# A change to a kernel

A Trainium2 kernel in raw Bass. Each change is traced through the code before it is run; then its result is given, and at the end why.

## The inputs

From the reference program:

~~~python
D_MODEL = 1024
BATCH = 1
SEQ = 1024
DEPTH = 2
DEC_BATCH = 8
DEC_SEQ = 4
PAST_LEN = 2048
PAGE_SIZE = 128
N_A = DEPTH // 2
N_B = DEPTH - N_A
POOL_WINDOWS = (2, 4, 8, 16)
N_POOL_GROUPS = len(POOL_WINDOWS)
W_A = 2 * D_MODEL
GW = W_A // N_POOL_GROUPS
POOL_BUF = max(POOL_WINDOWS) - 1
HEAD_DIM = 64
N_HEADS = D_MODEL // HEAD_DIM
W_B = N_HEADS * HEAD_DIM
Q_BLOCK = 128
EPS = 1e-6
NEG = -1e30
F_BIAS_CENTER = 3.0
kernel_name = 'yoco_pool_forgetting_attention_step'
_drawn_inputs = setup_inputs
def setup_inputs(seed: int = 0) -> dict:
    key = jax.random.key(seed)
    ks = jax.random.split(key, 24)
    f32 = jnp.float32
    n_pages = PAST_LEN // PAGE_SIZE
    n_used = DEC_BATCH * n_pages
    n_phys = n_used + n_used // 4
    nrm = lambda k, s, sc: jax.random.normal(k, s, f32) * sc
    page_table = jax.random.permutation(ks[0], n_phys)[:n_used].reshape(DEC_BATCH, n_pages).astype(jnp.int32)
    kv_w = jnp.concatenate([
        nrm(ks[1], (D_MODEL, 2 * W_B), D_MODEL ** -0.5),
        nrm(ks[2], (D_MODEL, N_HEADS), 0.1 * D_MODEL ** -0.5)], axis=1)
    return {
        'x_prompt': nrm(ks[3], (BATCH, SEQ, D_MODEL), 1.0),
        'x_sample': nrm(ks[4], (DEC_BATCH, DEC_SEQ, D_MODEL), 1.0),
        'state_pool': nrm(ks[5], (N_A, DEC_BATCH, POOL_BUF, W_A), 1.0),
        'cache_k': nrm(ks[6], (n_phys, PAGE_SIZE, N_HEADS, HEAD_DIM), 1.0),
        'cache_v': nrm(ks[7], (n_phys, PAGE_SIZE, N_HEADS, HEAD_DIM), 1.0),
        'cache_logf': jax.nn.log_sigmoid(F_BIAS_CENTER + nrm(ks[8], (n_phys, PAGE_SIZE, N_HEADS), 0.5)),
        'page_table': page_table,
        'c_prompt': nrm(ks[9], (BATCH, D_MODEL), 1.0),
        'c_sample': nrm(ks[10], (DEC_BATCH, D_MODEL), 1.0),
        'ada_w': nrm(ks[11], (DEPTH, D_MODEL, 3 * D_MODEL), 0.5 * D_MODEL ** -0.5),
        'ada_b': nrm(ks[12], (DEPTH, 3 * D_MODEL), 0.02),
        'pre_g': 1.0 + nrm(ks[13], (DEPTH, D_MODEL), 0.05),
        'post_g': 1.0 + nrm(ks[14], (DEPTH, D_MODEL), 0.05),
        'a_in_w': nrm(ks[15], (N_A, D_MODEL, 2 * W_A), D_MODEL ** -0.5),
        'a_grp_w': nrm(ks[16], (N_A, N_POOL_GROUPS, GW, GW), GW ** -0.5),
        'a_scale': 1.0 + nrm(ks[17], (N_A, W_A), 0.1),
        'a_out_w': nrm(ks[18], (N_A, W_A, D_MODEL), W_A ** -0.5),
        'kv_g': 1.0 + nrm(ks[19], (D_MODEL,), 0.05),
        'kv_w': kv_w,
        'f_b': F_BIAS_CENTER + nrm(ks[20], (N_HEADS,), 0.5),
        'b_in_w': nrm(ks[21], (N_B, D_MODEL, 2 * W_B), D_MODEL ** -0.5),
        'b_out_w': nrm(ks[22], (N_B, W_B, D_MODEL), W_B ** -0.5),
    }
def setup_inputs(seed=0):
    import zlib
    import numpy as np
    out = dict(_drawn_inputs(seed))
    spreads = {}
    factors = {'cache_logf': 3.233, 'post_g': 2.787}
    for name, (base, spread) in spreads.items():
        noise = np.random.default_rng([zlib.crc32(name.encode()), seed]).standard_normal(out[name].shape)
        drawn = base * np.exp(spread * noise) if base else spread * noise
        out[name] = __import__('jax').numpy.asarray(drawn.astype(out[name].dtype))
    for name, factor in factors.items():
        out[name] = (out[name] * factor).astype(out[name].dtype)
    return out
~~~

## The kernel

This version passes the check below. Parts that the changes do not touch are left out, as marked.

~~~python
from contextlib import ExitStack
import concourse.bass as bass
from concourse import mybir
ALU = mybir.AluOpType
ACT = mybir.ActivationFunctionType
AX_X = mybir.AxisListType.X
F32 = mybir.dt.float32
F32R = mybir.dt.float32r
I32 = mybir.dt.int32
P = 128
D = 1024
KD = D // P
SEQ = 1024
QB = SEQ // P
NB = 8
NT = 4
NS = NB * NT
T = SEQ + NS
TT = QB + 1
NCH = 3
CH = T // NCH
W_A = 2 * D
KA = W_A // P
WINDOWS = (2, 4, 8, 16)
NG = len(WINDOWS)
GT = KA // NG
HIST = max(WINDOWS) - 1
SEG = HIST + NT
UW = HIST + SEQ + NB * SEG
NCOND = 1 + NB
NH = 16
HD = 64
NP = NH // 2
# ... lines 34 to 37 left out
EPS = 1e-6
NEG = -1e30
BANK = 512
RAW = 2
SPL = 2
# ... lines 43 to 48 stand in the diff
def stream_weights(sp, w, jobs):
    for j, src in enumerate(jobs):
        stream_weight(sp, w, j, src)
def stream_weight(sp, w, j, src):
    if j >= RAW:
        sp.wait_ge(w["split"], j - RAW + 1)
    sp.dma_start(w["raw"][:, j % RAW, 0:src.shape[1], 0:src.shape[2]], src).then_inc(
        w["landed"][j % RAW], 16)
def split_first_high(act, w, src):
    kt = src.shape[1]
    act.wait_ge(w["landed"][0], 16)
    act.copy(w["hi"][:, 0, 0:kt, :], w["raw"][:, 0, 0:kt, :]).then_inc(w["hi_ready"], 1)
def split_first_low(dve, w, src):
    kt = src.shape[1]
    dve.wait_ge(w["hi_ready"], 1)
    dve.tensor_tensor(w["lo"][:, 0, 0:kt, :], w["raw"][:, 0, 0:kt, :], w["hi"][:, 0, 0:kt, :].bitcast(F32),
                      ALU.subtract).then_inc(w["split"], 1)
def split_weights(pool, w, jobs):
    pool.wait_ge(w["split"], 1)
    for j, src in enumerate(jobs):
        if j == 0:
            continue
        kt = src.shape[1]
        raw, hi, lo = (w[n][:, j % r, 0:kt, :] for n, r in (("raw", RAW), ("hi", SPL), ("lo", SPL)))
        pool.wait_ge(w["landed"][j % RAW], 16 * (j // RAW + 1))
        if j >= SPL:
            pool.wait_ge(w["used"], j - SPL + 1)
# ... lines 76 to 81 stand in the diff
    for k in range(kt):
        if moving_ready is not None:
            pe.wait_ge(moving_ready, k0 + k + 1)
        for s, (wt, act) in enumerate(((hi, act_hi), (hi, act_lo), (lo, act_hi))):
# ... lines 86 to 93 left out
def build(nc, x_prompt, x_sample, state_pool, cache_k, cache_v, cache_logf, page_table, c_prompt,
# ... lines 95 to 99 left out
    base = (nc.sbuf_base + 31) // 32 * 32
    top = nc.sbuf_usable_end // 32 * 32
    size = {F32: 4, F32R: 4, I32: 4}
    class Arena:
        def __init__(self, at):
            self.at = at
        def take(self, name, shape, dt=F32):
            n = size[dt]
            for d in shape[1:]:
                n *= d
            t = nc.alloc_sbuf_tensor_at(name, shape, dt, offset=self.at)
            self.at = (self.at + n + 31) // 32 * 32
            assert self.at <= top, (name, self.at - top)
            return t
    stage_sems = []
    def sem(name):
        stage_sems.append(nc.alloc_semaphore(name))
        return stage_sems[-1]
# ... lines 118 to 121 left out
    def end_stage():
        nc.clear_and_free_semaphores(list(stage_sems))
        stage_sems.clear()
        nc.all_engine_barrier()
    def scratch(name, shape):
        return nc.dram_tensor(name, shape, F32, kind="Internal").ap()
    gate_d = scratch("gate_d", (2, NCOND, D))
# ... lines 129 to 136 left out
    x_p = x_prompt.rearrange("a (t p) d -> p (a t) d", p=P)
    x_s = x_sample.rearrange("b t d -> (b t) d")
# ... lines 139 to 146 left out
    def w_tiles(mat, k0, kt, n0, n):
        return mat[k0 * P:(k0 + kt) * P, n0:n0 + n].rearrange("(k p) n -> p k n", p=P)
    keep = Arena(base)
    ident = keep.take("ident", [P, P])
    modA = keep.take("modA", [P, 2, KD, NCOND])
    modB = keep.take("modB", [P, 2, KD, NCOND])
    kvg = keep.take("kvg", [P, KD])
    asc = keep.take("asc", [P, KA])
# ... lines 155 to 158 left out
    act_at = keep.at
    actH = keep.take("actH", [P, KA, T], F32R)
    actL_at = keep.at
    actL = keep.take("actL", [P, KA, T], F32R)
    free = keep.at
# ... lines 164 to 167 left out
    ps = ctx.enter_context(nc.psum_tensor("ps", [P, 8, BANK], F32))
    acc = [ps[:, 0:3, :], ps[:, 3:6, :]]
# ... lines 170 to 174 left out
            "landed": [sem(f"w_landed_{tag}{i}") for i in range(RAW)],
            "hi_ready": sem(f"w_hi_ready_{tag}"),
            "split": sem(f"w_split_{tag}"),
            "used": sem(f"w_used_{tag}"),
        }
    def chainer(name):
        s, n = sem(name), [0]
        def link(eng, ins):
            n[0] += 1
            ins.then_inc(s, 1)
            eng.wait_ge(s, n[0])
        return link
# ... lines 187 to 196 stand in the diff
            self.full = sem(f"full_{tag}")
            self.rounds = [(g, k) for g in range(QB // 4) for k in range(KD)]
        def parts(self, lo, hi):
            nt = len(self.targets)
            for n in range(lo, hi):
# ... lines 202 to 204 left out
        def pe(self, pe, x_tok, x_ready, x_count, lo=0, hi=None):
            nt, hi = len(self.targets), len(self.rounds) if hi is None else hi
            for n in range(lo, hi):
                g, k = self.rounds[n]
                pe.wait_ge(x_ready, x_count(4 * g + 3))
# ... lines 210 to 216 stand in the diff
            if hi < n:
                return
# ... lines 219 to 225 stand in the diff
            for m, k0, A, B, g, k, n in self.parts(0, len(self.rounds)):
                act.wait_ge(self.full, m + 1)
                act.copy(actH[:, k0 + k, g * BANK:(g + 1) * BANK], self.tmp[:, m % self.TMP, :]).then_inc(self.high, 1)
        def low_part(self, eng, m, k0, g, k):
            cols = slice(g * BANK, (g + 1) * BANK)
            eng.wait_ge(self.high, m + 1)
            eng.tensor_tensor(actL[:, k0 + k, cols], self.tmp[:, m % self.TMP, :],
                              actH[:, k0 + k, cols].bitcast(F32), ALU.subtract).then_inc(self.low[m % 2], 1)
        def pool(self, pool, lo=0, hi=None):
            for m, k0, A, B, g, k, n in self.parts(lo, len(self.rounds) if hi is None else hi):
                if m % 2:
                    self.low_part(pool, m, k0, g, k)
        def dve(self, dve, link, lo=0, hi=None):
            tmp, hi = self.tmp, len(self.rounds) if hi is None else hi
# ... lines 240 to 246 stand in the diff
                    ins = dve.tensor_scalar(t, src, A[:, k, 0:1], B[:, k, 0:1], ALU.mult, ALU.add)
                else:
                    ins = dve.tensor_scalar(t, src, A[:, k:k + 1], None, ALU.mult)
                ins.then_inc(self.full, 1)
# ... lines 251 to 255 left out
            self.low_part(dve, m - 2, *every[m - 2])
            dve.wait_ge(self.low[0], m // 2)
# ... lines 258 to 264 stand in the diff
                v = t.rearrange("p (k b t) -> p k b t", k=KD, b=NB)
                s4 = src.rearrange("p (k b t) -> p k b t", k=KD, b=NB)
                for k in range(KD):
                    if B is not None:
                        bc = A[:, k, 1:NCOND].unsqueeze(2).broadcast_to([P, NB, NT])
                        ins = dve.tensor_tensor(v[:, k], s4[:, k], bc, ALU.mult)
                    else:
                        ins = dve.tensor_scalar(v[:, k], s4[:, k], A[:, k:k + 1], None, ALU.mult)
                link(dve, ins)
                if B is not None:
                    for k in range(KD):
                        bc = B[:, k, 1:NCOND].unsqueeze(2).broadcast_to([P, NB, NT])
                        ins = dve.tensor_tensor(v[:, k], v[:, k], bc, ALU.add)
# ... lines 278 to 449 stand in the diff
            c0 = gr * GT * P
            for i in range(GT):
                jobs.append(w_tiles(a_in_w[0], 0, KD, c0 + i * P, P))
                kinds.append(("u", gr, i))
            for i0 in range(0, GT, 2):
                for i in (i0, i0 + 1):
                    jobs.append(w_tiles(a_in_w[0], 0, KD, W_A + c0 + i * P, P))
                    kinds.append(("z", gr, i))
# ... lines 458 to 517 stand in the diff
                    if j >= 2:
                        act.wait_ge(s_pout[j % 2], 32 * (j // 2))
                    act.copy(po_p[:, j % 2], ps[0:HIST, 7, 0:P]).then_inc(s_pkfree, 1)
                    act.copy(po_s[:, j % 2], ps[0:NB * HIST, 7, P:2 * P]).then_inc(s_pkfree, 1)
                    act.wait_ge(s_pkfree, 2 * (j + 1))
                    c = slice(j * P, (j + 1) * P)
                    act.dma_start(pool_prompt[0, 0, :, c], po_p[:, j % 2]).then_inc(s_pout[j % 2], 16)
                    act.dma_start(pool_sample[0].rearrange("b r c -> (b r) c")[:, c],
                                  po_s[:, j % 2]).then_inc(s_pout[j % 2], 16)
# ... lines 527 to 529 left out
                for n, (kind, gr, i) in enumerate(kinds):
                    j = gr * GT + i
                    A = acc[n % 2]
# ... lines 533 to 536 left out
                    if kind == "u":
# ... lines 538 to 547 left out
                        act.copy(actH[:, PH + i, :], pooled[:, :]).then_inc(s_ph, 1)
                        late_u.append(j)
                    else:
                        if j >= 2:
                            act.wait_ge(s_g, j - 1)
                        act.activation(as_thirds(sz[:, j % 2]), thirds(A), ACT.Silu).then_inc(s_sz, 1)
                    while late_u and (late_u[0] < j or kind != "u"):
# ... lines 555 to 568 stand in the diff
                    j = gr * GT + i
# ... lines 570 to 578 stand in the diff
                        while step < size_w:
                            lo = 2 * step - 1
                            link(dve, dve.tensor_tensor(win[:, at, lo:UW], src[:, lo:UW], src[:, lo - step:UW - step], ALU.add))
                            src, ws, at, step = win[:, at], W_s[at], 1 - at, 2 * step
# ... lines 583 to 601 left out
                        dve.tensor_tensor(actL[:, PH + i, :], pooled[:, :], actH[:, PH + i, :].bitcast(F32),
                                          ALU.subtract).then_inc(s_pl, 1)
                    elif kind == "m":
                        dve.wait_ge(w["used"], n + 1)
                        dve.wait_ge(s_sz, j + 1)
                        if j >= 2:
                            dve.wait_ge(s_gout[j % 2], 16 * (j // 2))
# ... lines 609 to 614 stand in the diff
            self.turned = sem(f"rows_turned_{tag}")
            self.read = sem(f"rows_read_{tag}")
        def pe(self, pe, m, src):
            for q, tiles in enumerate(self.PARTS):
                c = 3 * m + q
                bank = 6 + c % 2
                if c >= 2:
                    pe.wait_ge(self.read, c - 1)
                for i in tiles:
                    r = rows_of(i)
                    mm = pe.transpose(ps[0:r, bank, (i % 4) * P:(i % 4 + 1) * P],
                                      src[:, i * P:i * P + r], ident[:, :])
                mm.then_inc(self.turned, 1)
        def dve(self, dve, m, dst):
            for q, tiles in enumerate(self.PARTS):
                bank = 6 + (3 * m + q) % 2
                dve.wait_ge(self.turned, 3 * m + q + 1)
                r = rows_of(tiles[0])
                dve.tensor_copy(dst[0:r, tiles[0]:tiles[-1] + 1, :],
                                ps[0:r, bank, 0:len(tiles) * P].rearrange("p (i n) -> p i n", n=P)).then_inc(self.read, 1)
# ... lines 635 to 651 left out
        def bank(self, g, k):
            return 2 * ((3 * g + 2) % 4) + k % 2
        def pe(self, pe, g, k, x_tok, x_ready):
            nt, q = len(self.targets), g * KD + k
            pe.wait_ge(x_ready, 3 * (g + 1))
            if k >= 2:
                pe.wait_ge(self.full, nt * (q - 1))
            tiles = [t for t in TOKEN_GROUPS[g] if t < QB]
            for i in range(len(tiles)):
                mm = pe.transpose(ps[:, self.bank(g, k), i * P:(i + 1) * P], x_tok[:, i, k * P:(k + 1) * P], ident[:, :])
            mm.then_inc(self.turned, 1)
# ... lines 663 to 669 left out
        def act(self, act, g):
            n = self.cols(g).stop - self.cols(g).start
            for m, slot, A, B, k in self.parts(g):
                act.wait_ge(self.full, m + 1)
                act.copy(actH[:, slot, self.cols(g)], self.tmp[:, m % 4, 0:n]).then_inc(self.high, 1)
# ... lines 675 to 679 left out
        def pool(self, pool, g):
            for m, slot, A, B, k in self.parts(g):
                if self.lower[m][0] == 1:
                    self.low_part(pool, g, m, slot)
# ... lines 684 to 738 left out
        junk = Arena(postg_at).take(f"junk_{tag}", [P, D])
        tmp = a.take(f"tmp_{tag}", [P, 4, 3 * P])
        ss = a.take(f"ss_{tag}", [P, 2, TT])
        rstd = a.take(f"rstd_{tag}", [P, 2, TT])
        jobs = [mat[k * P:(k + 1) * P, :].rearrange("p (a n) -> p a n", a=KD) for g in TOKEN_GROUPS for k in range(nk)]
        s_in = [sem(f"s_in_{tag}{i}") for i in range(4)]
        s_high, s_low = sem(f"s_high_{tag}"), sem(f"s_low_{tag}")
        s_g, s_gs, s_G, s_init = (sem(f"{n}_{tag}") for n in ("s_gin", "s_gsin", "s_G", "s_init"))
        s_x = [sem(f"s_x{i}_{tag}") for i in range(3)]
        s_y, s_ya, s_yd = (sem(f"{n}_{tag}") for n in ("s_y", "s_ya", "s_yd"))
        s_ss, s_ss2, s_var, s_std = (sem(f"{n}_{tag}") for n in ("s_ss", "s_ss2", "s_var", "s_std"))
        s_scaled, s_new, s_xn, s_out = sem(f"s_scaled_{tag}"), sem(f"s_new_{tag}"), sem(f"s_xn_{tag}"), s_xout[layer]
        link = chainer(f"dve_chain_{tag}")
        normed = GroupTranspose(tag, targets, tmp) if targets else None
        each = 2 if targets else 1
# ... lines 754 to 779 left out
            def _(pool):
                split_weights(pool, w, jobs)
                if normed:
                    normed.pool(pool, len(TOKEN_GROUPS) - 1)
# ... lines 784 to 918 left out
        kinds = [("k", p) for p in range(NP)] + [(x, p) for x in "vqz" for p in range(NP)]
# ... lines 920 to 922 left out
        jobs = [w_tiles(col[x][0], 0, KD, col[x][1] + p * P, NH if x == "f" else P) for x, p in kinds]
        tiles = [x for x in kinds if x[0] != "f"]
# ... lines 925 to 933 left out
        link, alink = chainer("dve_chain4"), chainer("act_chain4")
        rows = TokenRows("c")
        outs_before = {}
        count = [0, 0]
# ... lines 938 to 964 left out
            def _(pool):
                split_weights(pool, w, jobs)
# ... lines 967 to 1061 left out
    def stage_attention():
        a = Arena(act_at)
        HG, QUAD = 4, 32
# ... lines 1065 to 1148 left out
        s_c, s_ones = sem("s_cst5"), sem("s_ones5")
# ... lines 1150 to 1153 left out
        s_PT, s_PTe, s_O, s_gate = (sem(n) for n in ("s_PT", "s_PTe", "s_O", "s_gate"))
# ... lines 1155 to 1159 left out
        link, plink = chainer("dve_chain5"), chainer("pool_chain5")
# ... lines 1161 to 1172 left out
        with nc.Block() as block:
# ... lines 1174 to 1501 left out
            def _(dve):
# ... lines 1503 to 1582 left out
                for s in range(STEPS):
# ... lines 1584 to 1595 left out
                    if work:
# ... lines 1597 to 1600 left out
                        elif what == "sample":
                            dve.wait_ge(s_side, sides_before[s] + 1)
                            o4 = ps[:, 6, 0:GC].rearrange("p (c q i t) -> p c q i t", c=2, q=HG, t=NT)
                            for c in range(2):
                                for h in range(2):
                                    rows, at = slice(h * HD, (h + 1) * HD), slice(n * NT, (n + 1) * NT)
                                    ins = dve.tensor_tensor(ogs[rows, c::2, at], o4[rows, c, :, 2 * c + h, :],
# ... lines 1608 to 1622 left out
                        dve.tensor_reduce(dstat[:, r % 2, 0:1], pmax[:, r % 2, 0:NGR + 1], AX_X, ALU.max,
                                          negate=True).then_inc(s_dmax, 1)
# ... lines 1625 to 1633 stand in the diff
    end_stage()
    stage_projections()
    end_stage()
# ... lines 1637 to 1645 left out
def kernel(**inputs):
# ... lines 1647 to 1652 left out
    for name in _INS:
        a = _np.ascontiguousarray(inputs[name])
        arrays[f"in_{name}_dram"] = a
        args.append(nc.dram_tensor(f"in_{name}_dram", a.shape, _mybir.dt.from_np(a.dtype), kind="ExternalInput").ap())
    for i, shape in enumerate(_OUTS):
        args.append(nc.dram_tensor(f"out_{i}_dram", shape, _mybir.dt.float32, kind="ExternalOutput").ap())
# ... lines 1659 to 1661 left out
~~~

## The check

Each version is built for the chip and then run in the instruction-level simulator with its race detector on. The run must end, and the outputs must be finite and agree with the reference within bounds. A version can fail by a data race, a semaphore race, a deadlock, NaN or inf, wrong values, a read of memory that it has not written, or a refusal by the build. The simulator fills memory that was never written with NaN and refuses most reads of bytes that still belong to an earlier tile.

## Change 1, to the kernel above

~~~diff
--- before.py
+++ after.py
@@ -43,6 +43,7 @@
 XR = 3
 KR = 3
 VR = 4
+QUAD = 32
 TOKEN_GROUPS = ((0, 1, 2), (3, 4, 5), (6, 7, 8))
 def rows_of(i):
     return P if i < QB else NS
@@ -76,6 +77,16 @@
         pool.tensor_copy(hi, raw).then_inc(w["hi_ready"], 1)
         pool.wait_ge(w["hi_ready"], j + 1)
         pool.tensor_tensor(lo, raw, hi.bitcast(F32), ALU.subtract).then_inc(w["split"], 1)
+def split_range(pool, w, jobs, lo, hi):
+    for j in range(lo, hi):
+        kt = jobs[j].shape[1]
+        raw, high, low = (w[n][:, j % r, 0:kt, :] for n, r in (("raw", RAW), ("hi", SPL), ("lo", SPL)))
+        pool.wait_ge(w["landed"][j % RAW], 16 * (j // RAW + 1))
+        if j >= SPL:
+            pool.wait_ge(w["used"], j - SPL + 1)
+        pool.tensor_copy(high, raw).then_inc(w["hi_ready"], 1)
+        pool.wait_ge(w["hi_ready"], j + 1)
+        pool.tensor_tensor(low, raw, high.bitcast(F32), ALU.subtract).then_inc(w["split"], 1)
 def product(pe, w, j, kt, acc, act_hi, act_lo, k0, first=True, last=True, moving_ready=None):
     pe.wait_ge(w["split"], j + 1)
     hi, lo = w["hi"], w["lo"]
@@ -187,10 +198,13 @@
     def b_t(ap):
         return ap[:, :, 1:NCOND].unsqueeze(3).broadcast_to([P, KD, NB, NT])
     class NormedTranspose:
-        BANKS = 4
+        BANKS = 2
         TMP = 4
+        def bank(self, n):
+            return 6 + n % self.BANKS
         def __init__(self, tag, targets, tmp):
             self.targets, self.tmp = targets, tmp
+            self.done = sem(f"done_{tag}")
             self.turned = sem(f"turned_{tag}")
             self.high = sem(f"high_{tag}")
             self.low = [sem(f"low{i}_{tag}") for i in range(2)]
@@ -210,7 +224,7 @@
                 if n >= self.BANKS:
                     pe.wait_ge(self.full, nt * (n - self.BANKS + 1))
                 for i in range(4):
-                    mm = pe.transpose(ps[:, n % self.BANKS, i * P:(i + 1) * P],
+                    mm = pe.transpose(ps[:, self.bank(n), i * P:(i + 1) * P],
                                       x_tok[:, 4 * g + i, k * P:(k + 1) * P], ident[:, :])
                 mm.then_inc(self.turned, 1)
             n = len(self.rounds)
@@ -219,7 +233,7 @@
             pe.wait_ge(x_ready, x_count(QB))
             pe.wait_ge(self.full, nt * (n - self.BANKS + 1))
             for k in range(KD):
-                mm = pe.transpose(ps[:, n % self.BANKS, k * NS:(k + 1) * NS],
+                mm = pe.transpose(ps[:, self.bank(n), k * NS:(k + 1) * NS],
                                   x_tok[0:NS, QB, k * P:(k + 1) * P], ident[0:NS, 0:NS])
             mm.then_inc(self.turned, 1)
         def act(self, act):
@@ -240,7 +254,7 @@
             every = [(k0, g, k) for _, k0, _, _, g, k, _ in self.parts(0, len(self.rounds))]
             for m, k0, A, B, g, k, n in self.parts(lo, hi):
                 dve.wait_ge(self.turned, n + 1)
-                src, t = ps[:, n % self.BANKS, :], tmp[:, m % self.TMP, :]
+                src, t = ps[:, self.bank(n), :], tmp[:, m % self.TMP, :]
                 if m >= self.TMP:
                     dve.wait_ge(self.low[m % 2], (m - self.TMP) // 2 + 1)
                 if B is not None:
@@ -258,7 +272,7 @@
             dve.wait_ge(self.low[1], m // 2)
             n = len(self.rounds)
             dve.wait_ge(self.turned, n + 1)
-            src = ps[:, n % self.BANKS, 0:KD * NS]
+            src = ps[:, self.bank(n), 0:KD * NS]
             t = tmp[:, 0, 0:KD * NS]
             for k0, A, B in self.targets:
                 hi, lo = (x[:, k0:k0 + KD, SEQ:T] for x in (actH, actL))
@@ -278,172 +292,45 @@
                     link(dve, ins)
                 t3 = t.rearrange("p (k n) -> p k n", k=KD)
                 link(dve, dve.tensor_copy(hi, t3))
-                link(dve, dve.tensor_tensor(lo, t3, hi.bitcast(F32), ALU.subtract))
-    def stage_conditioning():
-        a = Arena(free)
-        crow = a.take("crow", [NCOND, D])
-        srow = a.take("srow", [NCOND, D])
-        scT = a.take("scT", [P, KD, NCOND])
-        adab = a.take("adab", [NCOND, 2, BANK])
-        mrow = a.take("mrow", [NCOND, 2, BANK])
-        preg = a.take("preg", [P, 2, KD])
-        x_tok = a.take("x_tok1", [P, TT, D])
-        junk = a.take("junk1", [P, D])
-        ss = a.take("ss1", [P, TT])
-        rstd = a.take("rstd1", [P, TT])
-        tmp = a.take("tmp1", [P, 4, BANK])
-        adaw = Arena(actL_at + KD * T * 4).take("adaw", [P, 2, KD, BANK])
-        chunks = [(l, n) for l in range(2) for n in range(3 * D // BANK)]
-        s_c, s_small, s_x = sem("s_c"), sem("s_small"), sem("s_x")
-        s_aw = [sem(f"s_aw{i}") for i in range(2)]
-        s_ab = [sem(f"s_ab{i}") for i in range(2)]
-        s_gate = [sem(f"s_gate{i}") for i in range(2)]
-        s_const, s_id = sem("s_const"), sem("s_id")
-        s_silu, s_cT, s_scT = sem("s_silu"), sem("s_cT"), sem("s_scT")
-        s_m, s_mrow, s_mT, s_mod = sem("s_m"), sem("s_mrow"), sem("s_mT"), sem("s_mod")
-        s_ss_init = sem("s_ss_init")
-        s_ss, s_var, s_std, s_xn = sem("s_ss"), sem("s_var"), sem("s_std"), sem("s_xn")
-        link = chainer("dve_chain1")
-        alink = chainer("act_chain1")
-        normed = NormedTranspose("l0", [(0, modA[:, 0], modB[:, 0])], tmp)
-        GATE = 2 * D // BANK
-        FIRST = GATE
-        def rounds_after(j):
-            each = len(normed.rounds) // (len(chunks) - FIRST)
-            return (j - FIRST) * each, (j - FIRST + 1) * each
-        with nc.Block() as block:
-            @block.sync
-            def _(sp):
-                sp.dma_start(crow[0:1, :], c_prompt).then_inc(s_c, 16)
-                sp.dma_start(crow[1:NCOND, :], c_sample).then_inc(s_c, 16)
-                with nc.allow_non_contiguous_dma(reason="small per-channel vectors"):
-                    sp.dma_start(preg[:, :, :], pre_g.rearrange("l (k p) -> p l k", p=P)).then_inc(s_small, 16)
-                    sp.dma_start(kvg[:, :], kv_g.rearrange("(k p) -> p k", p=P)).then_inc(s_small, 16)
-                    sp.dma_start(asc[:, :], a_scale.rearrange("a (k p) -> p (a k)", p=P)).then_inc(s_small, 16)
-                for j, (l, n) in enumerate(chunks):
-                    if j >= 2:
-                        sp.wait_ge(s_m, j - 1)
-                        sp.wait_ge(s_mrow, j - 1)
-                    sp.dma_start(adaw[:, j % 2], w_tiles(ada_w[l], 0, KD, n * BANK, BANK)).then_inc(s_aw[j % 2], 16)
-                    sp.dma_start(adab[:, j % 2], ada_b[l:l + 1, n * BANK:(n + 1) * BANK].broadcast_to(
-                        [NCOND, BANK])).then_inc(s_ab[j % 2], 16)
-                    if j == 1:
-                        sp.dma_start(x_tok[:, 0:QB, :], x_p).then_inc(s_x, 16)
-                        sp.dma_start(x_tok[0:NS, QB, :], x_s).then_inc(s_x, 16)
-            @block.gpsimd
-            def _(pool):
-                pool.memset(ident[:, :], 0.0).then_inc(s_id, 1)
-                pool.wait_ge(s_id, 1)
-                pool.affine_select(out=ident[:, :], in_=ident[:, :], compare_op=ALU.not_equal, fill=1.0,
-                                   base=0, pattern=[[-1, P]], channel_multiplier=1).then_inc(s_const, 1)
-                for j, (l, n) in enumerate(chunks):
-                    if n >= GATE:
-                        pool.wait_ge(s_mrow, j + 1)
-                        pool.dma_start(gate_d[l, :, (n - GATE) * BANK:(n - GATE + 1) * BANK],
-                                       mrow[:, j % 2]).then_inc(s_gate[j % 2], 16)
-                    if j >= FIRST:
-                        normed.pool(pool, *rounds_after(j))
-                pool.wait_ge(s_gate[0], 32)
-                pool.wait_ge(s_gate[1], 32)
-            @block.scalar
-            def _(act):
-                act.wait_ge(s_c, 32)
-                act.activation(srow[:, :], crow[:, :], ACT.Silu).then_inc(s_silu, 1)
-                act.wait_ge(s_x, 32)
-                act.wait_ge(s_ss_init, 1)
-                for i in range(TT):
-                    r = rows_of(i)
-                    if i:
-                        act.wait_ge(s_ss, i)
-                    act.activation(junk[0:r, :], x_tok[0:r, i, :], ACT.Square,
-                                   accum_out=ss[0:r, i:i + 1]).then_inc(s_ss, 1)
-                act.wait_ge(s_var, 1)
-                act.activation(rstd[:, :], rstd[:, :], ACT.Sqrt).then_inc(s_std, 1)
-                normed.act(act)
-            @block.tensor
-            def _(pe):
-                pe.wait_ge(s_silu, 1)
-                pe.wait_ge(s_const, 1)
-                for k in range(KD):
-                    mm = pe.transpose(ps[:, 4, k * NCOND:(k + 1) * NCOND], srow[:, k * P:(k + 1) * P],
-                                      ident[0:NCOND, 0:NCOND])
-                mm.then_inc(s_cT, 1)
-                pe.wait_ge(s_scT, 1)
-                turned = 0
-                for j, (l, n) in enumerate(chunks):
-                    pe.wait_ge(s_aw[j % 2], 16 * (j // 2 + 1))
-                    if j >= 2:
-                        pe.wait_ge(s_mrow, j - 1)
-                    for k in range(KD):
-                        mm = pe.matmul(ps[0:NCOND, 6 + j % 2, :], scT[:, k, :], adaw[:, j % 2, k, :],
-                                       start=(k == 0), stop=(k == KD - 1))
-                    mm.then_inc(s_m, 1)
-                    if n < GATE:
-                        pe.wait_ge(s_mrow, j + 1)
-                        if turned:
-                            pe.wait_ge(s_mod, turned)
-                        for i in range(BANK // P):
-                            mm = pe.transpose(ps[:, 5, i * NCOND:(i + 1) * NCOND],
-                                              mrow[:, j % 2, i * P:(i + 1) * P], ident[0:NCOND, 0:NCOND])
-                        mm.then_inc(s_mT, 1)
-                        turned += 1
-                    if j >= FIRST:
-                        normed.pe(pe, x_tok, s_xn, lambda i: i + 1, *rounds_after(j))
-            @block.vector
-            def _(dve):
-                dve.memset(ss[:, :], 1.0).then_inc(s_ss_init, 1)
-                dve.wait_ge(s_cT, 1)
-                dve.tensor_copy(scT[:, :, :], ps[:, 4, 0:KD * NCOND].rearrange("p (k c) -> p k c", k=KD)).then_inc(s_scT, 1)
-                turned = 0
-                gates = [0, 0]
-                for j, (l, n) in enumerate(chunks):
-                    dve.wait_ge(s_m, j + 1)
-                    dve.wait_ge(s_ab[j % 2], 16 * (j // 2 + 1))
-                    if gates[j % 2]:
-                        dve.wait_ge(s_gate[j % 2], 16 * gates[j % 2])
-                    if turned:
-                        dve.wait_ge(s_mT, turned)
-                    dve.tensor_tensor(mrow[:, j % 2], ps[0:NCOND, 6 + j % 2, :], adab[:, j % 2], ALU.add).then_inc(s_mrow, 1)
-                    if n >= GATE:
-                        gates[j % 2] += 1
-                    else:
-                        turned += 1
-                        dve.wait_ge(s_mT, turned)
-                        for i in range(BANK // P):
-                            k = (n % 2) * (BANK // P) + i
-                            src = ps[:, 5, i * NCOND:(i + 1) * NCOND]
-                            if n < D // BANK:
-                                ins = dve.tensor_copy(modB[:, l, k, :], src)
-                            else:
-                                if turned == 3 and i == 0:
-                                    dve.wait_ge(s_small, 48)
-                                ins = dve.tensor_scalar(modA[:, l, k, :], src, 1.0, preg[:, l, k:k + 1], ALU.add, ALU.mult)
-                        ins.then_inc(s_mod, 1)
-                    if j == FIRST - 1:
-                        dve.wait_ge(s_ss, TT)
-                        dve.tensor_scalar(rstd[:, :], ss[:, :], 1.0 / D, EPS, ALU.mult, ALU.add).then_inc(s_var, 1)
-                        dve.wait_ge(s_std, 1)
-                        link(dve, dve.reciprocal(rstd[:, :], rstd[:, :]))
-                        for i in range(TT):
-                            r = rows_of(i)
-                            dve.tensor_scalar(x_tok[0:r, i, :], x_tok[0:r, i, :], rstd[0:r, i:i + 1], None,
-                                              ALU.mult).then_inc(s_xn, 1)
-                        dve.wait_ge(s_mod, turned)
-                    if j >= FIRST:
-                        normed.dve(dve, link, *rounds_after(j))
-    def stage_pooling():
+                dve.tensor_tensor(lo, t3, hi.bitcast(F32), ALU.subtract).then_inc(self.done, 1)
+    def stage_entry():
         a = Arena(free)
         w = weight_ring("a", a)
+        x_tok = Arena(a.at).take("x_tok1", [P, TT, D])
         U = a.take("U", [P, 2, UW])
         win = a.take("win", [P, 2, UW])
         pooled = a.take("pooled", [P, T])
         sz = a.take("sz", [P, 2, T])
         g = a.take("g", [P, 2, T])
-        hist = Arena(actL_at + (KD + GT) * T * 4).take("hist", [NB * HIST, W_A])
         pk = a.take("pk", [P, 2, HIST + NB * HIST])
         po_p = a.take("po_p", [HIST, 2, P])
         po_s = a.take("po_s", [NB * HIST, 2, P])
         inv = a.take("inv", [P, HIST])
+        scT = a.take("scT", [P, KD, QUAD])
+        preg = a.take("preg", [P, 2, KD])
+        ss = a.take("ss1", [P, TT])
+        rstd = a.take("rstd1", [P, TT])
+        SLOT = T * 4
+        b = Arena(act_at + KD * SLOT)
+        hist = b.take("hist", [NB * HIST, W_A])
+        b = Arena(act_at + (KD + 2) * SLOT)
+        crow = b.take("crow", [NCOND, D])
+        b = Arena(act_at + (KD + 3) * SLOT)
+        srow = b.take("srow", [NCOND, D])
+        tmp = Arena(actL_at + KD * SLOT).take("tmp1", [P, 4, BANK])
+        junk = Arena(actL_at + (KD + 2) * SLOT).take("junk1", [P, D])
+        b = Arena(act_at + (KD + GT) * SLOT)
+        ada = [b.take(f"ada{i}", [P, 4 * BANK]) for i in range(2)]
+        ada.append(Arena(actL_at + (KD + GT) * SLOT).take("ada2", [P, 4 * BANK]))
+        histT = Arena(actL_at + (KD + GT + 2) * SLOT).take("histT", [P, KA, NB * HIST])
+        COLS = ([(0, 0), (0, BANK), (0, 2 * BANK), (0, 3 * BANK)],
+                [(0, 2 * D), (0, 2 * D + BANK), (1, 2 * D), (1, 2 * D + BANK)],
+                [(1, 0), (1, BANK), (1, 2 * BANK), (1, 3 * BANK)])
+        items = [(n, k) for n in range(3) for k in range(KD + 1)]
+        landings, count = [], [0, 0, 0]
+        for r, (n, k) in enumerate(items):
+            count[r % 3] += 64 if k == KD else 32 if n == 1 else 16
+            landings.append(count[r % 3])
         PH = KD
         jobs, kinds = [], []
         for gr in range(NG):
@@ -458,60 +345,195 @@
                 for i in (i0, i0 + 1):
                     jobs.append(w_tiles(a_grp_w[0, gr], 0, GT, i * P, P))
                     kinds.append(("m", gr, i))
-        s_hist, s_inv, s_pad = sem("s_hist"), sem("s_inv"), sem("s_pad")
-        s_hT, s_hU = sem("s_hT"), sem("s_hU")
+        PIECE = {4 + 2 * n: KD + 1 + n + n // KD for n in range(2 * KD)}
+        BIAS = {20: 1, 36: 2}
+        s_c, s_small, s_hist = sem("s_c"), sem("s_small"), sem("s_hist")
+        s_x = [sem(f"s_x{i}") for i in range(3)]
+        s_ad = [sem(f"s_ad{i}") for i in range(3)]
+        s_const, s_id, s_inv, s_pad = sem("s_const"), sem("s_id"), sem("s_inv"), sem("s_pad")
+        s_silu, s_cT, s_scT = sem("s_silu"), sem("s_cT"), sem("s_scT")
+        s_ak, s_mrow, s_mT, s_mod, s_gates = sem("s_ak"), sem("s_mrow"), sem("s_mT"), sem("s_mod"), sem("s_gates")
+        s_ss_init, s_ss, s_var, s_std, s_xn = (sem(n) for n in ("s_ss_init", "s_ss", "s_var", "s_std", "s_xn"))
+        s_hT, s_hc, s_hU = sem("s_hT"), sem("s_hc"), sem("s_hU")
         s_U = sem("s_U")
         s_pooled, s_ph, s_pl = sem("s_pooled"), sem("s_ph"), sem("s_pl")
         s_pk, s_pkT, s_pkfree = sem("s_pk"), sem("s_pkT"), sem("s_po")
         s_sz, s_g = sem("s_sz"), sem("s_g")
         s_gout = [sem(f"s_gout{i}") for i in range(2)]
-        link = chainer("dve_chain2")
+        link, plink = chainer("dve_chain1"), chainer("pool_chain1")
+        normed = NormedTranspose("l0", [(0, modA[:, 0], modB[:, 0])], tmp)
+        HALF = len(normed.rounds) // 2
         U_s = [U[:, i, HIST + SEQ:UW].rearrange("p (b s) -> p b s", s=SEG) for i in range(2)]
         W_s = [win[:, i, HIST + SEQ:UW].rearrange("p (b s) -> p b s", s=SEG) for i in range(2)]
+        X3 = (range(0, 3), range(3, 6), range(6, 9))
         with nc.Block() as block:
             @block.sync
             def _(sp):
-                sp.dma_start(hist[:, :], state_pool[0].rearrange("b r c -> (b r) c")).then_inc(s_hist, 16)
-                stream_weights(sp, w, jobs)
+                def condition(r):
+                    n, k = items[r]
+                    if r >= 3:
+                        was, wk = items[r - 3]
+                        if wk < KD:
+                            sp.wait_ge(s_ak, was * KD + wk + 1)
+                        elif was == 0:
+                            sp.wait_ge(s_mT, 1)
+                        else:
+                            sp.wait_ge(s_gates, 64)
+                    buf, landed = ada[r % 3], s_ad[r % 3]
+                    if k == KD:
+                        for q, (l, c) in enumerate(COLS[n]):
+                            sp.dma_start(buf[q * QUAD:q * QUAD + NCOND, 0:BANK],
+                                         ada_b[l:l + 1, c:c + BANK].broadcast_to([NCOND, BANK])).then_inc(landed, 16)
+                    elif n == 1:
+                        for l in range(2):
+                            sp.dma_start(buf[:, l * D:(l + 1) * D], ada_w[l][k * P:(k + 1) * P, 2 * D:3 * D]).then_inc(landed, 16)
+                    else:
+                        l = COLS[n][0][0]
+                        sp.dma_start(buf[:, :], ada_w[l][k * P:(k + 1) * P, 0:2 * D]).then_inc(landed, 16)
+                sp.dma_start(crow[0:1, :], c_prompt).then_inc(s_c, 16)
+                sp.dma_start(crow[1:NCOND, :], c_sample).then_inc(s_c, 16)
+                for r in range(3):
+                    condition(r)
+                with nc.allow_non_contiguous_dma(reason="small per-channel vectors"):
+                    sp.dma_start(preg[:, :, :], pre_g.rearrange("l (k p) -> p l k", p=P)).then_inc(s_small, 16)
+                    sp.dma_start(kvg[:, :], kv_g.rearrange("(k p) -> p k", p=P)).then_inc(s_small, 16)
+                    sp.dma_start(asc[:, :], a_scale.rearrange("a (k p) -> p (a k)", p=P)).then_inc(s_small, 16)
+                for r in range(3, KD + 1):
+                    condition(r)
+                for n, src in enumerate(jobs):
+                    stream_weight(sp, w, n, src)
+                    if n + 4 in PIECE:
+                        r = PIECE[n + 4]
+                        condition(r)
+                        if items[r][1] == KD - 1:
+                            condition(r + 1)
             @block.gpsimd
             def _(pool):
+                pool.memset(ident[:, :], 0.0).then_inc(s_id, 1)
+                pool.wait_ge(s_id, 1)
+                pool.affine_select(out=ident[:, :], in_=ident[:, :], compare_op=ALU.not_equal, fill=1.0,
+                                   base=0, pattern=[[-1, P]], channel_multiplier=1).then_inc(s_const, 1)
+                pool.memset(scT[:, :, :], 0.0).then_inc(s_const, 1)
                 for t in range(HIST):
                     pool.memset(inv[:, t:t + 1], 1.0 / (t + 1)).then_inc(s_inv, 1)
+                split_range(pool, w, jobs, 0, 2)
+                normed.pool(pool)
+                pool.wait_ge(normed.turned, len(normed.rounds) + 1)
                 for i in range(2):
                     pool.memset(U[:, i, 0:HIST], 0.0).then_inc(s_pad, 1)
                     pool.memset(win[:, i, :], 0.0).then_inc(s_pad, 1)
-                split_weights(pool, w, jobs)
+                split_range(pool, w, jobs, 2, len(jobs))
             @block.tensor
             def _(pe):
+                def condition(r):
+                    n, k = items[r]
+                    pe.wait_ge(s_ad[r % 3], landings[r])
+                    for q in range(4):
+                        mm = pe.matmul(ps[q * QUAD:(q + 1) * QUAD, 4 if n == 0 else 6, :], scT[:, k, :],
+                                       ada[r % 3][:, q * BANK:(q + 1) * BANK], start=k == 0, stop=k == KD - 1)
+                    mm.then_inc(s_ak, 1)
+                def turn_condition(n):
+                    pe.wait_ge(s_mrow, n + 1)
+                    r = n * (KD + 1) + KD
+                    for i in range(BANK // P):
+                        mm = pe.transpose(ps[:, 5 if n == 0 else 6, i * P:(i + 1) * P], ada[r % 3][:, i * P:(i + 1) * P],
+                                          ident[:, :])
+                    mm.then_inc(s_mT, 1)
                 def finish_tile(j):
                     pe.wait_ge(s_pk, j + 1)
                     if j:
                         pe.wait_ge(s_pkfree, 2 * j)
                     pe.transpose(ps[0:HIST, 7, 0:P], pk[:, j % 2, 0:HIST], ident[:, :])
                     pe.transpose(ps[0:NB * HIST, 7, P:2 * P], pk[:, j % 2, HIST:], ident[:, :]).then_inc(s_pkT, 1)
+                pe.wait_ge(s_silu, 1)
+                pe.wait_ge(s_const, 2)
+                for k in range(KD):
+                    mm = pe.transpose(ps[:, 5, k * NCOND:(k + 1) * NCOND], srow[:, k * P:(k + 1) * P],
+                                      ident[0:NCOND, 0:NCOND])
+                mm.then_inc(s_cT, 1)
+                pe.wait_ge(s_scT, 1)
+                for r in range(4):
+                    condition(r)
                 pe.wait_ge(s_hist, 16)
-                late = None
+                for m in range(4):
+                    for i in range(4):
+                        j = 4 * m + i
+                        mm = pe.transpose(ps[:, m, i * NB * HIST:(i + 1) * NB * HIST], hist[:, j * P:(j + 1) * P],
+                                          ident[0:NB * HIST, 0:NB * HIST])
+                    mm.then_inc(s_hT, 1)
+                for r in range(4, KD):
+                    condition(r)
+                normed.pe(pe, x_tok, s_xn, lambda i: i + 1, 0, 2)
+                turn_condition(0)
+                normed.pe(pe, x_tok, s_xn, lambda i: i + 1, 2, HALF)
+                def step(n, c, k):
+                    for p, (wt, act) in enumerate((("hi", actH), ("hi", actL), ("lo", actH))):
+                        mm = pe.matmul(acc[n][:, c, 0:CH], w[wt][:, n, k, :], act[:, k, c * CH:(c + 1) * CH],
+                                       start=k == 0 and p == 0, stop=k == KD - 1 and p == 2)
+                    return mm
+                pe.wait_ge(s_hc, 4)
+                pe.wait_ge(s_mod, 1)
+                pe.wait_ge(w["split"], 2)
+                for k in range(KD):
+                    normed.pe(pe, x_tok, s_xn, lambda i: i + 1, HALF + k, HALF + k + 1)
+                    pe.wait_ge(normed.low[k % 2], k // 2 + 1)
+                    step(0, 0, k)
+                    step(1, 0, k)
+                for n in range(2):
+                    for k in range(KD):
+                        m = HALF + k
+                        pe.wait_ge(normed.low[m % 2], m // 2 + 1)
+                        step(n, 1, k)
+                pe.wait_ge(normed.done, 1)
+                for n in range(2):
+                    for k in range(KD):
+                        mm = step(n, 2, k)
+                    mm.then_inc(w["used"], 1)
+                late = 1
                 for n, (kind, gr, i) in enumerate(kinds):
                     j = gr * GT + i
-                    if kind == "u":
-                        if j:
-                            pe.wait_ge(s_hU, j)
-                        pe.transpose(ps[:, 6, 0:NB * HIST], hist[:, j * P:(j + 1) * P],
-                                     ident[0:NB * HIST, 0:NB * HIST]).then_inc(s_hT, 1)
-                    if n >= 2:
-                        was, gw, iw = kinds[n - 2]
-                        pe.wait_ge({"u": s_U, "z": s_sz, "m": s_g}[was], gw * GT + iw + 1)
+                    if n < 2:
+                        continue
+                    was, gw, iw = kinds[n - 2]
+                    pe.wait_ge({"u": s_U, "z": s_sz, "m": s_g}[was], gw * GT + iw + 1)
                     if kind == "m":
                         pe.wait_ge(s_pl, (gr + 1) * GT)
                         product(pe, w, n, GT, acc[n % 2], actH, actL, PH)
                     else:
                         product(pe, w, n, KD, acc[n % 2], actH, actL, 0)
+                    if n == 2:
+                        finish_tile(0)
                     if late is not None:
                         finish_tile(late)
                     late = j if kind == "u" else None
+                    if n in PIECE:
+                        if PIECE[n] == 2 * (KD + 1):
+                            pe.wait_ge(s_mrow, 2)
+                        condition(PIECE[n])
+                    if n == 38:
+                        turn_condition(2)
             @block.scalar
             def _(act):
-                split_first_high(act, w, jobs[0])
+                for q, tiles in enumerate(X3):
+                    full = [i for i in tiles if i < QB]
+                    act.dma_start(x_tok[:, full[0]:full[-1] + 1, :], x_p[:, full[0]:full[-1] + 1, :]).then_inc(s_x[q], 16)
+                act.dma_start(x_tok[0:NS, QB, :], x_s).then_inc(s_x[2], 16)
+                act.dma_start(hist[:, :], state_pool[0].rearrange("b r c -> (b r) c")).then_inc(s_hist, 16)
+                act.wait_ge(s_c, 32)
+                act.activation(srow[:, :], crow[:, :], ACT.Silu).then_inc(s_silu, 1)
+                act.wait_ge(s_ss_init, 1)
+                for q, tiles in enumerate(X3):
+                    act.wait_ge(s_x[q], 32 if q == 2 else 16)
+                    for i in tiles:
+                        r = rows_of(i)
+                        if i:
+                            act.wait_ge(s_ss, i)
+                        act.activation(junk[0:r, :], x_tok[0:r, i, :], ACT.Square,
+                                       accum_out=ss[0:r, i:i + 1]).then_inc(s_ss, 1)
+                    act.wait_ge(s_var, q + 1)
+                    at = slice(tiles[0], tiles[-1] + 1)
+                    act.activation(rstd[:, at], rstd[:, at], ACT.Sqrt).then_inc(s_std, 1)
+                normed.act(act)
                 late_u, late_g = [], []
                 def finish_tile(j):
                     act.wait_ge(s_pkT, j + 1)
@@ -555,14 +577,60 @@
                         finish_tile(late_u.pop(0))
                     while late_g and late_g[0] < j - 1:
                         store_g(late_g.pop(0))
+                    if gr == 2 and kind == "u" and i == 0:
+                        act.wait_ge(s_mrow, 2)
+                        r = 2 * KD + 1
+                        for q, (l, c) in enumerate(COLS[1]):
+                            act.dma_start(gate_d[l, :, c - 2 * D:c - 2 * D + BANK],
+                                          ada[r % 3][q * QUAD:q * QUAD + NCOND, 0:BANK]).then_inc(s_gates, 16)
                 for j in late_g:
                     store_g(j)
+                act.wait_ge(s_gates, 64)
                 for i in range(2):
                     act.wait_ge(s_gout[i], 16 * KA // 2)
                     act.wait_ge(s_pout[i], 32 * KA // 2)
             @block.vector
             def _(dve):
-                split_first_low(dve, w, jobs[0])
+                def add_bias(n):
+                    r = n * (KD + 1) + KD
+                    row = ada[r % 3][:, 0:BANK]
+                    dve.wait_ge(s_ak, KD * (n + 1))
+                    dve.wait_ge(s_ad[r % 3], landings[r])
+                    dve.tensor_tensor(row, ps[:, 4 if n == 0 else 6, :], row, ALU.add).then_inc(s_mrow, 1)
+                def modulation(n, l):
+                    m = ps[:, 5 if n == 0 else 6, :].rearrange("p (i q r) -> p q i r", i=4, q=4)
+                    dve.wait_ge(s_mT, l + 1)
+                    if l == 0:
+                        dve.wait_ge(s_small, 48)
+                    dve.tensor_copy(modB[:, l].rearrange("p (q i) r -> p q i r", q=2), m[:, 0:2, :, 0:NCOND])
+                    for q in range(2):
+                        k = slice(4 * q, 4 * q + 4)
+                        ins = dve.scalar_tensor_tensor(
+                            out=modA[:, l, k, :], in0=m[:, 2 + q, :, 0:NCOND], scalar=1.0,
+                            in1=preg[:, l, k].unsqueeze(2).broadcast_to([P, 4, NCOND]), op0=ALU.add, op1=ALU.mult)
+                    ins.then_inc(s_mod, 1)
+                dve.memset(ss[:, :], 1.0).then_inc(s_ss_init, 1)
+                dve.wait_ge(s_cT, 1)
+                dve.wait_ge(s_const, 2)
+                dve.tensor_copy(scT[:, :, 0:NCOND], ps[:, 5, 0:KD * NCOND].rearrange("p (k c) -> p k c", k=KD)).then_inc(s_scT, 1)
+                for q, tiles in enumerate(X3):
+                    v = rstd[:, tiles[0]:tiles[-1] + 1]
+                    dve.wait_ge(s_ss, tiles[-1] + 1)
+                    dve.tensor_scalar(v, ss[:, tiles[0]:tiles[-1] + 1], 1.0 / D, EPS, ALU.mult, ALU.add).then_inc(s_var, 1)
+                    dve.wait_ge(s_std, q + 1)
+                    link(dve, dve.reciprocal(v, v))
+                    for i in tiles:
+                        r = rows_of(i)
+                        dve.tensor_scalar(x_tok[0:r, i, :], x_tok[0:r, i, :], rstd[0:r, i:i + 1], None,
+                                          ALU.mult).then_inc(s_xn, 1)
+                for m in range(4):
+                    dve.wait_ge(s_hT, m + 1)
+                    dve.tensor_copy(histT[:, 4 * m:4 * m + 4, :].rearrange("p j r -> p (j r)"),
+                                    ps[:, m, 0:4 * NB * HIST]).then_inc(s_hc, 1)
+                add_bias(0)
+                modulation(0, 0)
+                dve.wait_ge(s_mod, 1)
+                normed.dve(dve, link)
                 dve.wait_ge(s_inv, HIST)
                 dve.wait_ge(s_pad, 4)
                 for n, (kind, gr, i) in enumerate(kinds):
@@ -570,9 +638,10 @@
                     u = U[:, j % 2]
                     if kind == "u":
                         size_w = WINDOWS[gr]
-                        dve.wait_ge(s_hT, j + 1)
+                        if j >= 2:
+                            dve.wait_ge(s_pk, j - 1)
                         dve.tensor_copy(U_s[j % 2][:, :, 0:HIST],
-                                        ps[:, 6, 0:NB * HIST].rearrange("p (b r) -> p b r", b=NB)).then_inc(s_hU, 1)
+                                        histT[:, j, :].rearrange("p (b r) -> p b r", b=NB)).then_inc(s_hU, 1)
                         dve.wait_ge(s_hU, j + 1)
                         dve.wait_ge(s_U, j + 1)
                         src, step, at = u, 1, 0
@@ -609,6 +678,10 @@
                         dve.scalar_tensor_tensor(out=as_thirds(g[:, j % 2]), in0=thirds(acc[n % 2]),
                                                  scalar=asc[:, j:j + 1], in1=as_thirds(sz[:, j % 2]),
                                                  op0=ALU.mult, op1=ALU.mult).then_inc(s_g, 1)
+                    if n in BIAS:
+                        add_bias(BIAS[n])
+                    if n == 39:
+                        modulation(2, 1)
     class TokenRows:
         PARTS = (range(0, 4), range(4, 8), range(8, 9))
         def __init__(self, tag):
@@ -1625,9 +1698,7 @@
                     if 0 <= r < NB and s % UN == 3:
                         dve.wait_ge(s_dexp, r + 1)
                         dve.reciprocal(dstat[:, r % 2, 2:3], dstat[:, r % 2, 1:2]).then_inc(s_dinv, 1)
-    stage_conditioning()
-    end_stage()
-    stage_pooling()
+    stage_entry()
     end_stage()
     stage_token_out(0, a_out_w[0], 2 * KD, g_d, lambda t: x_p[:, t, :] if t < QB else x_s,
                     [(0, kvg, None), (KD, modA[:, 1], modB[:, 1])])
~~~

### Trace

1. Diff, in order.
 - QUAD = 32 and `split_range` are new; `split_range` is the weight split over a job range (sems landed, used, hi_ready, split).
 - `NormedTranspose`: two banks, 6 and 7, instead of four; the last `lo` write increments the new sem `done`.
 - Stages 1 and 2 merge into `stage_entry`. x_tok lies over U/win/pooled/sz/g; hist, crow, srow, ada0 and ada1 lie in actH slots 8 to 15; tmp, junk, ada2 and histT lie in actL slots 8 to 15.
 - `items` (27 pieces), `landings`, `PIECE` and `BIAS` are new. Sync streams ada pieces among the weights.
 - Pool builds ident, zeroes scT, splits jobs 0 and 1, then does the low parts, the pads and the rest.
 - PE: conditioning in bank 4, then 6; histT in banks 0-3; the first two products are hand-interleaved.
 - Act: loads, statistics, gate stores. Vector: bias, modulation, histT. The calls at the end change.

2. Overlays. A slot is 1056*4 = 4224 bytes. hist needs 8192 of 8448; crow and srow 4096 each in one slot; ada0+ada1 16384 of 16896; tmp 8192 of 8448; histT 16*120*4 = 7680 of 8448. All fit. Pooled parts use slots 8..11 only, so ada and histT survive the stage. x_tok is 36864 bytes; U..g end at 40192, so pk and scT lie clear of it.

3. Do pads overwrite x_tok too early? Pool does `pool.wait_ge(normed.turned, len(normed.rounds) + 1)`, which is 17, the last transpose of x_tok. Those transposes follow s_xn, which follows s_ss, so the Act and Vector accesses are also behind it. Closed.

4. Two transpose banks. Round n waits full >= n-1; the sample round 16 uses bank 6 and waits full >= 15, so round 14 was read. Bank 6 is next used by piece 9 at n=4, after `pe.wait_ge(normed.done, 1)`. Closed.

5. Interleaved products. `step(0,0,k)` writes bank 0 and `step(1,0,k)` bank 3, after s_hc >= 4. Bank 4 was read by add_bias(0), ordered by s_mrow 1; bank 5 by modulation, ordered by s_mod 1. Each chunk has its own bank, so no `start` clears another's bits. low[k%2] >= k//2+1 gives slot k of group 0; m = 8+k gives group 1. Correct.

6. Conditioning operands. Four matmuls with M = 32 write PSUM partitions 0, 32, 64 and 96 of one bank. The Trainium skill's PSUM page gives bits cleared per bank and quadrant, so four starts do not disturb one another. scT columns 9..31 are zeroed, and Vector waits s_const 2 before its copy. add_bias reads all 128 partitions; rows outside the bias DMA hold the earlier piece. The transposed column is i*128 + q*32 + r, which matches "p (i q r)". Values hold.

7. landings. Piece r adds 64 for a bias, 32 for n==1, else 16, matching the DMAs. The next piece on the same sem waits for the reader of r-3. No early fill.

8. Now the wait graph of Sync. Kinds per group: 4 u, then z z m m z z m m, 12 in all. So group 1 is n=12..23 and group 2 starts at n=24. PIECE maps 4+2n to 9+n+n//8: 4->9, 18->16, 20->18, 22->19, 24->20, 34->25.
 First trip: Sync at n=0 streams weight 0, then condition(9) waits s_ak >= 7; PE reaches 8 before it needs split. Fine.
 Middle trip: n=14 gives condition(16), which needs s_ak 13 (piece 13, PE n=12), then condition(17), which needs s_ak 14, from PE n=14. Weight 14 is already streamed. Fine.
 n=16: piece 18 needs piece 15, PE n=16, weight 16 streamed. n=18: piece 19 needs piece 16 at PE n=18. Fine.

9. Sync at n=20: `stream_weight(sp, w, n, src)` streams weight 20, then n+4 = 24 is in PIECE and condition(20) runs. items[17] = (1, 8), so wk is KD and was is 1: `sp.wait_ge(s_gates, 64)`. Who raises s_gates? Only the Act block under `if gr == 2 and kind == "u" and i == 0`, inside the job loop, hence at n=24 and at the end of that trip.

10. Can Act reach that point while Sync holds weight 21 and later back? PE's product(21) does `pe.wait_ge(w["split"], j + 1)`, here 22. Pool's split of job 21 waits landed[1] >= 16*(21//2+1) = 176, which needs weight 21's DMA, behind the blocked wait. So PE stops before product 21, and used stays at 21.
 Act at n=21 applies Silu to acc[1], the result of product 21; at n=24 it copies product 24 into U. The line where Act waits for the product is left out. A printed route gives the same dependence: Act's z at n=28 is too late to matter, but Vector's m at n=22 prints `dve.wait_ge(w["used"], n + 1)`, so s_g cannot pass 6, and the `while late_g and late_g[0] < j - 1` drain at n=24 (j=8) stores tile 6, which needs that product. Without any such wait Act would read sums not yet made, which the passing code cannot do. Act therefore stays short of the gate stores.

11. The cycle: Sync waits s_gates 64; Act waits product 21 (and 24); PE waits split 22; Pool waits weight 21; Sync would issue it next. Is another increment possible? s_mrow 2 arrives at Vector n=20, since s_ak 16 comes from PE n=18, but the stores still sit at Act n=24. No other line increments s_gates. The cycle is independent of schedule.

12. Other waits. Vector's `s_pk, j - 1` protects U[j%2]. add_bias(2) at n=36 needs s_ak 24 from PE n=34, and turn_condition(2) at n=38 needs s_mrow 3; these are consistent but never reached. Early pk: Act at n=1 finishes tile 0 after PE's finish_tile(0) at n=2, which needs only s_U 1 and split 3; no cycle. Space: the printed pool allocations grow by about 1.2 KB; the total cannot be formed because of omitted lines.

13. Weighing: the overlays and bank moves seem ordered, and no operand looks illegal. The certain fault is the gate store placed at job 24 while Sync demands it at job 20, before weights 21 to 24. The forecast is a deadlock midway through the merged stage.

Verdict before the run: it deadlocks (chance of passing: 4 in 100).

### Result

The version deadlocked.

~~~text
DeadlockException: Deadlock detected!
simulate(): machine quiescent with 40 timeline(s) still parked — deadlock:
  core 0 I-187: parked on SemWait { wait: SyncWait { sync_type: semaphore, id: 132, ant_name: Some("s_gates"), wait_mode: sem_ge_imm, wait_value: Some(64), wait_reg: None }, receive_overhead_ns: 0 }
  core 0 I-2165: parked on SemWait { wait: SyncWait { sync_type: semaphore, id: 110, ant_name: Some("w_split_a"), wait_mode: sem_ge_imm, wait_value: Some(22), wait_reg: None }, receive_overhead_ns: 29 }
~~~

## Trying a fix

Steps 9 to 11 found it: I-187 is Sync's `s_gates` 64 for piece 20, I-2165 PE's `w_split_a` 22 for product 21. The store must need no weight past 20. Job 20 (`z`, tile 6) fits: `s_mrow` 2 comes at Vector's n=20. Sync's order stays.

~~~diff
--- before.py
+++ after.py
@@ -578,5 +578,5 @@
                     while late_g and late_g[0] < j - 1:
                         store_g(late_g.pop(0))
-                    if gr == 2 and kind == "u" and i == 0:
+                    if gr == 1 and kind == "z" and i == 2:
                         act.wait_ge(s_mrow, 2)
                         r = 2 * KD + 1
~~~

Weight 20 is issued before the blocked wait, so product 20 can run. `add_bias(1)` needs `s_ak` 16 from PE's job 18 and Vector's job 19, neither behind Act's job 20, so `s_mrow` 2 arrives and the stores release Sync. Later pieces wait only for matmuls of weights already issued. The risk is a left-out Act line that skips `z` trips, or an unseen fault in groups 2 and 3 or the next stage. Chance of passing: 83 in 100.

The patched version passed the check.

The pass confirms that stores at Act's job 20 release Sync and that the later pieces run through; it was not run on a chip. The patch cures the fault: buffer reuse still waits for the stores. It gives up no part of the change, but Act now waits for `s_mrow` 2 before its jobs 21 to 24. Moving piece 20 and the pieces after it later in `PIECE`, with the jobs of `add_bias(2)`, `turn_condition(2)` and `modulation(2, 1)` moved to match, is another way, not run here.

## Why change 1 failed

The rule comes from the code: a queue that waits cannot issue the load its releaser needs. Before the change these weights were streamed in a later stage than the conditioning loads, where Sync loaded `hist` and then ran only `stream_weights`. The conditioning stage before it sent the gates from Pool's queue, and Sync itself had no wait on `s_gate`. A chip would hang too, since the semaphore waits themselves form the cycle.

The trace in hindsight. The forecast was right, with the real cause. Steps 9 and 10 decided it, and the message repeats both waits. Step 12 is false in "needs only s_U 1 and split 3": `finish_tile(0)` also does `pe.wait_ge(s_pk, j + 1)`, so `s_pk` 1 is needed; no cycle follows from it. Step 10 rested on left-out lines for Act's wait on the product and for what fills `late_g`; the deadlock bears out that Act stayed short of the stores. The patched version's pass settles, for the simulator only, the overlays and banks that the trace closed. It also reaches the later waits of step 12 at jobs 36 and 38, which the patch left in place.

To carry over. When two streams of loads share one queue, find for each wait on that queue what releases it, and check that every load of the queue that the releaser needs, directly or through other engines, is issued before the wait.
